# A change to a kernel

A Trainium2 kernel in raw Bass. Each change is traced through the code before it is run; then its result is given, and at the end why.

## The inputs

From the reference program:

~~~python
D_MODEL = 1024
BATCH = 1
SEQ = 256
DEPTH = 2
EPS = 1e-6
RET_HEADS = 4
RET_DK = 128
RET_DV = 128
RET_CHUNK = 128
ROPE_BASE = 10000.0
DA_PATTERNS = ((128, 1), (512, 4), (2048, 16))
DA_HEADS_PER_GROUP = 4
DA_HEADS = DA_HEADS_PER_GROUP * len(DA_PATTERNS)
DA_DH = 64
ML_HEADS = 4
ML_DK = 64
ML_DV = 128
ML_CHUNK = 128
ML_CONV = 4
D_FF = 2816
N_EXPERTS = 8
TOP_K = 2
D_FF_EXPERT = 3584
SPLIT_SIZES = (RET_HEADS * RET_DK, RET_HEADS * RET_DK, RET_HEADS * RET_DV, RET_HEADS * RET_DV,
               DA_HEADS * DA_DH, DA_HEADS * DA_DH, DA_HEADS * DA_DH,
               ML_HEADS * ML_DK, ML_HEADS * ML_DK, ML_HEADS * ML_DV, ML_HEADS * ML_DV, ML_HEADS, ML_HEADS,
               D_MODEL, D_MODEL, D_MODEL)
P_IN = sum(SPLIT_SIZES)
kernel_name = 'hybrid_gated_retention_dilattn_mlstm_moe'
_drawn_inputs = setup_inputs
def setup_inputs(seed: int = 0) -> dict:
    key = jax.random.key(seed)
    ks = jax.random.split(key, 24)
    f32 = jnp.float32
    def nrm(k, shape, scale):
        return jax.random.normal(k, shape, f32) * scale
    n_dense = (DEPTH + 1) // 2
    n_moe = DEPTH // 2
    ret_w = RET_HEADS * RET_DV
    da_out = DA_HEADS_PER_GROUP * DA_DH
    ml_w = ML_HEADS * ML_DV
    return {
        'x': nrm(ks[0], (BATCH, SEQ, D_MODEL), 1.0),
        'norm1_w': 1.0 + nrm(ks[1], (DEPTH, D_MODEL), 0.05),
        'w_in': nrm(ks[2], (DEPTH, D_MODEL, P_IN), D_MODEL ** -0.5),
        'ret_norm_w': 1.0 + nrm(ks[3], (DEPTH, ret_w), 0.05),
        'da_q_norm_w': 1.0 + nrm(ks[4], (DEPTH, DA_DH), 0.05),
        'da_k_norm_w': 1.0 + nrm(ks[5], (DEPTH, DA_DH), 0.05),
        'ml_conv_w': nrm(ks[6], (DEPTH, ML_CONV, 2 * ML_HEADS * ML_DK), ML_CONV ** -0.5),
        'ml_i_bias': nrm(ks[7], (DEPTH, ML_HEADS), 0.1),
        'ml_f_bias': jnp.linspace(3.0, 6.0, ML_HEADS, dtype=f32)[None, :] + nrm(ks[8], (DEPTH, ML_HEADS), 0.1),
        'ml_norm_w': 1.0 + nrm(ks[9], (DEPTH, ml_w), 0.05),
        'w_br_ret': nrm(ks[10], (DEPTH, ret_w, D_MODEL), ret_w ** -0.5),
        'w_br_da': nrm(ks[11], (DEPTH, da_out, D_MODEL), da_out ** -0.5),
        'w_br_ml': nrm(ks[12], (DEPTH, ml_w, D_MODEL), ml_w ** -0.5),
        'w_out': nrm(ks[13], (DEPTH, D_MODEL, D_MODEL), D_MODEL ** -0.5),
        'norm2_w': 1.0 + nrm(ks[14], (DEPTH, D_MODEL), 0.05),
        'ffn_w_gate': nrm(ks[15], (n_dense, D_MODEL, D_FF), D_MODEL ** -0.5),
        'ffn_w_up': nrm(ks[16], (n_dense, D_MODEL, D_FF), D_MODEL ** -0.5),
        'ffn_w_down': nrm(ks[17], (n_dense, D_FF, D_MODEL), D_FF ** -0.5),
        'moe_w_router': nrm(ks[18], (n_moe, D_MODEL, N_EXPERTS), D_MODEL ** -0.5),
        'moe_b_router': nrm(ks[19], (n_moe, N_EXPERTS), 0.01),
        'moe_w_gate': nrm(ks[20], (n_moe, N_EXPERTS, D_MODEL, D_FF_EXPERT), D_MODEL ** -0.5),
        'moe_w_up': nrm(ks[21], (n_moe, N_EXPERTS, D_MODEL, D_FF_EXPERT), D_MODEL ** -0.5),
        'moe_w_down': nrm(ks[22], (n_moe, N_EXPERTS, D_FF_EXPERT, D_MODEL), D_FF_EXPERT ** -0.5),
    }
def setup_inputs(seed=0):
    import zlib
    import numpy as np
    out = dict(_drawn_inputs(seed))
    spreads = {}
    factors = {'da_q_norm_w': 7.983, 'da_k_norm_w': 4.295, 'ml_i_bias': 64.0, 'moe_b_router': 3.716}
    for name, (base, spread) in spreads.items():
        noise = np.random.default_rng([zlib.crc32(name.encode()), seed]).standard_normal(out[name].shape)
        drawn = base * np.exp(spread * noise) if base else spread * noise
        out[name] = __import__('jax').numpy.asarray(drawn.astype(out[name].dtype))
    for name, factor in factors.items():
        out[name] = (out[name] * factor).astype(out[name].dtype)
    return out
~~~

## The kernel

This version passes the check below. Parts that the changes do not touch are left out, as marked.

~~~python
from contextlib import ExitStack
import math
import numpy as np
import concourse.bass as bass
from concourse import mybir
F32 = mybir.dt.float32
F32R = mybir.dt.float32r
I32 = mybir.dt.int32
ALU = mybir.AluOpType
ACT = mybir.ActivationFunctionType
AX = mybir.AxisListType.X
P = 128
D = 1024
KD = D // P
S = 256
TT = S // P
# ... lines 17 to 26 left out
NE, FE = 8, 3584
C = 512
SLOT = 4 * C
KH = KD // 2
BLK = 3 * P
GATES = 2 * MH
# ... lines 33 to 52 left out
A_SLOTS = 2 + 2 * N_LOOP + 6 + 2 * N_G + 2 + 1 + 2 + 4
F_CHUNKS = FF // C
F_SLOTS = 6 * (F_CHUNKS + 1)
E_CHUNKS = FE // C
E_SLOTS = 6 * E_CHUNKS
F_TILES = TT * (F_CHUNKS + 1)
# ... lines 59 to 61 left out
EXTRA = TT * S // P - 1
ITEMS = NE + EXTRA
FEW = 3
FEW_LANES = 6
WIDE = 2 * C
HC = P // 2
E_LANES = tuple(s % 4 for s in range(4)) + tuple(s % 3 for s in range(6)) + tuple(s % 4 for s in range(E_SLOTS - 10))
E_HEAD, E_PAIR = 10, 2 * ROUND
CAP = P
# ... lines 71 to 80 left out
CONST = {}
SMALL = {}
def _place(table, parts):
    at = 0
# ... lines 85 to 93 left out
def build(nc, a):
    with ExitStack() as ctx:
# ... lines 96 to 99 left out
        def over(place, name, shape, dt, at=0):
            return nc.alloc_sbuf_tensor_at("sb_" + name, shape, dt, offset=home[place] + at)
        def sem(name):
            return ctx.enter_context(nc.semaphore(name))
# ... lines 104 to 113 left out
        ahi = sb("ahi", [P, 4, S], F32R)
        alo = sb("alo", [P, 4, S], F32R)
# ... lines 116 to 122 left out
        eid = sb("eid", [1, 16], I32)
        idx = sb("idx", [P, 12 + ITEMS], I32)
        ps = ctx.enter_context(nc.psum_tensor("ps", [P, 8, 512], F32))
        tok_rows = nc.dram_tensor("tok_rows_dram", [S, D], F32).ap()
        ml_rows = nc.dram_tensor("ml_rows_dram", [MH, S], F32).ap()
        out_rows = nc.dram_tensor("out_rows_dram", [ITEMS * P, D], F32).ap()
# ... lines 129 to 133 left out
        ysb = over("w4a", "ysb", [P, D], F32)
        yhi = over("w4a", "yhi", [P, D], F32R)
        ylo = over("w4b", "ylo", [P, D], F32R)
        spread = over("rows", "spread", [P, S], F32R)
        def con(name):
            return const[:, CONST[name][0]:CONST[name][1]]
        def par(name, at, n=1):
            return small[:, SMALL[name][0] + at:SMALL[name][0] + at + n]
        zf = z[:, :, :].rearrange("p t n -> p (t n)")
        ident, tri, ones, iota = con("ident"), con("tri"), con("ones"), con("iota")
# ... lines 144 to 147 left out
        def stat(at, n):
            return st[:, at:at + n]
# ... lines 150 to 167 left out
        tokf, rest = stat(364, TT), stat(370, TT)
        cnt, big, rank = stat(372, 8), stat(380, 8), stat(388, 8)
        eidf = stat(396, 16)
# ... lines 171 to 188 left out
        at = 2 * TT * C
        pick = spare[:, at:at + TT * CAP].rearrange("p (t n) -> p t n", t=TT)
        at_decay = CONST["decay"][0]
        rows_of = (w1t, const[:, at_decay:at_decay + TT * D].rearrange("p (t d) -> p t d", t=TT))
# ... lines 193 to 199 stand in the diff
        def ranked(at, n):
            return const[:, at_rank + at:at_rank + at + n]
        places_of = ranked(0, 2 * NE)
        room, runs, key = ranked(16, NE), ranked(24, NE), ranked(32, NE)
# ... lines 204 to 209 stand in the diff
        few_t = (act_sb[:, 1, :].rearrange("p (b n) -> p b n", b=4),
                 sil_sb[:, 1, 0:C // 2].rearrange("p (b n) -> p b n", b=2))
        ml_value = z[:, :, Z_MV:Z_MO].rearrange("p t (h n) -> p t h n", n=MDV + 1)
        ml_sum = ps[:, 4:8, 0:2 * (MDV + 1)].rearrange("p b (c n) -> p b c n", n=MDV + 1)
        router = ahi[:, 0, 0:KD * 2 * NE].rearrange("p (k c e) -> p k c e", c=2, e=NE)
        logit_rows, fold = w4a[0:2 * NE, 0, 0:S], stat(340, NE)[0:2 * NE]
        raw_a = [sem(f"raw_a{i}") for i in range(6)]
        raw_b = [sem(f"raw_b{i}") for i in range(RING_B)]
        hi_done = sem("hi_done")
        split = sem("split")
        narrow_hi, narrow_lo = sem("narrow_hi"), sem("narrow_lo")
        total_in, mean_ok, root_ok, half_ok = sem("total_in"), sem("mean_ok"), sem("root_ok"), sem("half_ok")
        used = sem("used")
        ident_in, consts_in, x_in, out_done = sem("ident_in"), sem("consts_in"), sem("x_in"), sem("out_done")
        x_more, raw_second = sem("x_more"), sem("raw_second")
        small_in, raw_first, hi_first, lo_first = sem("small_in"), sem("raw_first"), sem("hi_first"), sem("lo_first")
        dve_chain = sem("dve_chain")
        x_rest = sem("x_rest")
# ... lines 228 to 237 left out
        rot_step = sem("rot_step")
        rqk_t, rqk_sb, rsc_mm, rsc_sb, rpv_mm, rpv_sq, ro_out = (
            sem(n) for n in ("rqk_t", "rqk_sb", "rsc_mm", "rsc_sb", "rpv_mm", "rpv_sq", "ro_out"))
        dsq, dsum, dn_ok = sem("dsq"), sem("dsum"), sem("dn_ok")
        dqk_t, dqk_sb, dsc_mm, dsc_sb, dexp, dp_t, dp_sb, dpv_mm, dpv_sb = (
            sem(n) for n in ("dqk_t", "dqk_sb", "dsc_mm", "dsc_sb", "dexp", "dp_t", "dp_sb", "dpv_mm", "dpv_sb"))
        dln, dlse, dwt, do_out = sem("dln"), sem("dlse"), sem("dwt"), sem("do_out")
        ml_stored, spread_in, mdw_in, mdw, msc_mm, msc_sb, mpv_mm, mh_sb, msq, mo_out = (
            sem(n) for n in ("ml_stored", "spread_in", "mdw_in", "mdw", "msc_mm", "msc_sb", "mpv_mm", "mh_sb", "msq", "mo_out"))
        ot_t, ot_hi, ot_lo, br_half, br_out = (sem(n) for n in ("ot_t", "ot_hi", "ot_lo", "br_half", "br_out"))
        sig_ok, x_end = sem("sig_ok"), sem("x_end")
        silu, a_ok, a_t, a_hi, a_lo, d_out = (sem(n) for n in ("silu", "a_ok", "a_t", "a_hi", "a_lo", "d_out"))
        router_mm, logit_sb, x_quarter, gather_pair = (
            sem(n) for n in ("router_mm", "logit_sb", "x_quarter", "gather_pair"))
        lg_mm, lg_e, lg_d, sel_ok, cnt_mm, rank_ok, route_ok = (
            sem(n) for n in ("lg_mm", "lg_e", "lg_d", "sel_ok", "cnt_mm", "rank_ok", "route_ok"))
        pick_ok, gather_mm, gt_hi, gt_lo, y_ok = (
# ... lines 255 to 265 stand in the diff
        def gathered(j, k):
            if first_item(j):
                return ps[:, (5, 6, 7, 2)[k // 2], k % 2 * P:(k % 2 + 1) * P]
            return ps[:, 5 + k // KH, k % KH * P:(k % KH + 1) * P]
        def number(layer, phase, s, r=0):
            at = layer * (A_SLOTS + F_SLOTS) + (A_SLOTS if phase == "B" else 0) + s
# ... lines 272 to 285 left out
        def wait_lo(eng, layer, phase, s, r=0):
            eng.wait_ge(split, number(layer, phase, s, r) + 1)
# ... lines 288 to 296 left out
        def hi_of(act, layer, phase, s, r=0):
# ... lines 298 to 301 left out
            if phase == "A" and s // 2 - 1 == Q_THIN:
                raw = raw[:, 0:n].rearrange("p (k n) -> p k n", k=KH)
                hi = whi[:, k, 0:n + KH * GATES].rearrange("p (k n) -> p k n", k=KH)
# ... lines 305 to 308 left out
        def lo_of(dve, layer, phase, s, r=0):
# ... lines 310 to 312 left out
            if phase == "A" and s // 2 - 1 == Q_THIN:
                raw = raw[:, 0:n].rearrange("p (k n) -> p k n", k=KH)
                hi, lo = (w[:, k, 0:n + KH * GATES].rearrange("p (k n) -> p k n", k=KH)
# ... lines 316 to 322 left out
        def e_lane(s):
            k = E_LANES[s % E_SLOTS]
            return (whi[:, k, :], wlo[:, k, :]) if k < RING_L else (whi4[:, :], wlo4[:, :])
# ... lines 326 to 331 left out
        def e_hi_of(act, s, g, r):
            wait_raw(act, s, g)
            if 0 <= s < RING_L and first_item(r):
                act.wait_ge(used, number(1, "B", s) + 1 - RING_L)
            elif s == RING_L and first_item(r):
                wait_lo(act, 1, "A", A_SLOTS - 1)
            else:
                wait_used(act, 1, "B", e_freed(s), r)
            nc.scalar.activation(e_lane(s)[0], ringb[:, s % RING_B, :], ACT.Copy).then_inc(hi_done, 1)
        def e_lo_of(dve, s, r):
            hi, lo = e_lane(s)
            dve.wait_ge(hi_done, number(1, "B", s, r) + 1)
            nc.vector.tensor_tensor(lo, ringb[:, s % RING_B, :], hi.bitcast(F32), ALU.subtract).then_inc(split, 1)
        def few_g(n, b=None):
            return (n + 1 if b is None else b) * E_CHUNKS + n * (E_CHUNKS - 1)
# ... lines 347 to 355 left out
        def wait_few(eng, s, n):
            eng.wait_ge(used_few, n * E_SLOTS + (s + 1))
# ... lines 358 to 386 left out
        def _(sp):
# ... lines 388 to 403 left out
            for layer in range(DEPTH):
# ... lines 405 to 455 left out
                else:
# ... lines 457 to 485 left out
                    def load_item(j, n, few_before, n_before):
# ... lines 487 to 509 left out
                    def load_few(j, n, b):
# ... lines 511 to 532 left out
                        for s in range(4):
                            fetch(32 + s, from_gu(s, slice(3 * WIDE, FE)))
                        for h in range(4):
                            fetch(36 + h, from_d(h, 2 * WIDE), k=2)
# ... lines 537 to 551 stand in the diff
                    sp.wait_ge(x_end, 2 * h + t + 1)
                    sp.dma_start(dst[:, t, h * C:(h + 1) * C], x[:, t, h * C:(h + 1) * C]).then_inc(out_done, 16)
            sp.wait_ge(out_done, 2 * TT * 16)
        @block.gpsimd
        def _(pool):
            def split_router():
# ... lines 558 to 562 left out
                pool.tensor_tensor(nlo, src, nhi.bitcast(F32), ALU.subtract).then_inc(narrow_lo, 1)
# ... lines 564 to 588 left out
            for layer in range(DEPTH):
                inverse_root(rstd2, ss2, D, rstd_ok)
                if layer == 0:
                    pool.wait_ge(table_clear, 1)
                    pool.dma_start(table.rearrange("(p i) o -> p (i o)", i=ITEMS), idx_all).then_inc(table_zero, 16)
                inverse_root(drs, dss, DH, root_ok)
                if layer == 0:
# ... lines 596 to 603 stand in the diff
                if layer == DEPTH - 1:
# ... lines 605 to 612 left out
            def link(ins):
                links[0] += 1
                ins.then_inc(pool_chain, 1)
                pool.wait_ge(pool_chain, links[0])
# ... lines 617 to 635 left out
            first_of, more_of = places_of[:, 0:NE], places_of[:, NE:]
            big = sums[:, 0, NE:]
            pool.wait_ge(rank_ok, 1)
# ... lines 639 to 653 stand in the diff
            link(pool.tensor_tensor(item_, pos, per_token(selx), ALU.mult))
            link(pool.tensor_tensor(item_, item_, per_token(first_of), ALU.add))
            link(pool.tensor_tensor(pos, pos, per_token(room), ALU.mult))
            link(pool.tensor_tensor(pos, posx, pos, ALU.subtract))
            link(pool.tensor_scalar(rowx, item_, float(CAP), None, ALU.mult))
# ... lines 659 to 663 left out
            link(pool.tensor_tensor(early, slotg[:, 0, :], slotg[:, 1, :], ALU.subtract))
            link(pool.tensor_scalar(late, early, 0.0, None, ALU.is_gt))
            link(pool.tensor_scalar(early, late, -1.0, 1.0, ALU.mult, ALU.add))
            low_then_high(slotx, slotg[:, 0, :], slotg[:, 1, :])
# ... lines 668 to 678 stand in the diff
            pool.tensor_tensor(rest, rest, slotg[:, 1, :], ALU.mult).then_inc(rest_ok, 1)
# ... lines 680 to 689 left out
            link(pool.tensor_scalar(found, found, 0.0, None, ALU.is_equal))
            for c in range(2):
                m = pool.tensor_tensor(found[:, :, c * NE:(c + 1) * NE], found[:, :, c * NE:(c + 1) * NE],
                                       iota[:, 0:NE].unsqueeze(1).to_broadcast([P, ITEMS, NE]), ALU.mult)
# ... lines 694 to 701 stand in the diff
            pool.dma_start(idx_all, table.rearrange("(p i) o -> p (i o)", i=ITEMS)).then_inc(table_rows, 16)
            pool.wait_ge(table_rows, 16)
# ... lines 704 to 742 stand in the diff
                    pool.indirect_dma_start(rows_of[c][:, t, :], None, out_rows,
# ... lines 744 to 751 left out
        def _(pe):
            def mm3(out, lh, ll, rh, rl, start, stop):
                nc.tensor.matmul(out, lh, rh, start=start, stop=False)
                nc.tensor.matmul(out, ll, rh, start=False, stop=False)
                return nc.tensor.matmul(out, lh, rl, start=False, stop=stop)
            def mm(out, l, r, start=True, stop=True):
                return nc.tensor.matmul(out, l, r, start=start, stop=stop)
# ... lines 759 to 761 left out
            def product(layer, phase, s, r, banks, lhs, rows0, first, last, n=C, k=KH, mid=None, ready=None,
# ... lines 763 to 768 left out
                hi = whi[:, ln, 0:k * n].rearrange("p (k n) -> p k n", k=k)
                lo = wlo[:, ln, 0:k * n].rearrange("p (k n) -> p k n", k=k)
# ... lines 771 to 801 left out
            for layer in range(DEPTH):
# ... lines 803 to 1129 left out
                def e_product(s, r, bank, item=None):
                    for h in range(2):
# ... lines 1132 to 1134 left out
                        hi, lo = (w.rearrange("p (k n) -> p k n", k=KH) for w in e_lane(s + h))
# ... lines 1136 to 1154 left out
                def e_down(s, n, r, h, at=0, first=False, last=False):
                    pe.wait_ge(a_lo, n + (F_TILES + 1))
                    wait_lo(pe, 1, "B", s + h, r)
                    hi, lo = (w.rearrange("p (k n) -> p k n", k=2) for w in e_lane(s + h))
                    for half in range(2):
                        for kk in range(2):
                            k = 2 * h + kk
                            m = mm3(ps[:, 3 + half, :], ahi[:, k, at:at + CAP], alo[:, k, at:at + CAP],
                                    hi[:, kk, half * C:(half + 1) * C], lo[:, kk, half * C:(half + 1) * C],
                                    first and k == 0, last and k == 3)
                    m.then_inc(used, 1)
# ... lines 1166 to 1174 left out
                def turn_gathered(n):
                    pe.wait_ge(tok_in, n * 16)
                    for k in range(KD):
                        m = turn(gathered(n, k), tok[:, k * P:(k + 1) * P])
                        if k % KH == KH - 1:
                            m.then_inc(gather_mm, 1)
                def turn_picks():
                    pe.wait_ge(late_pick, 1)
# ... lines 1183 to 1209 stand in the diff
                        if first and q * kn % KH == 0:
                            pe.wait_ge((gt_hi, gt_lo)[q * kn // KH], j * 2 + 4)
# ... lines 1212 to 1218 left out
                        m.then_inc(used_few, 1)
                def few_gate(s, j, n, g, ch, wide=True, first=False):
                    pe.wait_ge(silu, ch + F_TILES)
                    few_product(s, j, n, g, 0, wide, first)
                def few_up(s, j, n, g, ch, wide=True):
                    pe.wait_ge(a_ok, ch + F_TILES)
                    few_product(s, j, n, g, 1, wide)
                def few_turn(ch, wide=True):
                    pe.wait_ge(a_ok, ch + (F_TILES + (2 if wide else 1)))
                    pe.wait_ge(a_hi, ch + F_TILES)
                    pe.wait_ge(a_lo, ch + F_TILES)
# ... lines 1230 to 1234 left out
                def few_down(s, n, g, ch, h, wide=True, first=False, last=False):
                    pe.wait_ge(a_hi, ch + (F_TILES + (2 if wide else 1)))
                    pe.wait_ge(a_lo, ch + (F_TILES + (2 if wide else 1)))
                    pe.wait_ge(*few_signal(s + h, n, g))
                    w = few_place(s + h).rearrange("p (k n) -> p k n", k=2)
                    for kk in range(2):
                        part, b = (h // 2, h % 2 * 2 + kk) if wide else (h, kk)
                        for c in range(2):
# ... lines 1243 to 1249 stand in the diff
                    for w in range(1, 3):
                        s = (0, 8, 20)[w]
                        few_gate(s, j, n, g, n0 + 2 * w)
                        few_turn(n0 + 2 * w - 2)
                        few_up(s + 4, j, n, g, n0 + 2 * w)
                        for h in range(4):
# ... lines 1256 to 1262 stand in the diff
                    few_turn(n0 + 6, wide=False)
                    for h in range(2, 4):
# ... lines 1265 to 1271 stand in the diff
                    def e_round(s, n, r, first=False):
                        e_gate(s, n, r)
# ... lines 1274 to 1278 left out
                    if first_item(j):
                        e_round(E_HEAD, n0 + 2, r0)
                        turn_picks()
                        e_round(E_HEAD + ROUND, n0 + 3, r0)
                    with pe.Fori(1 if first_item(j) else 0, (E_CHUNKS - 3) // 2) as i:
                        for c in range(2):
                            e_round(E_HEAD + c * ROUND, i * 2 + n0 + 2 + c, i * 2 + r0)
# ... lines 1286 to 1315 stand in the diff
                for b in banks:
                    act.wait_ge(done, dcount + b + 1)
# ... lines 1318 to 1324 left out
            nc.scalar.activation(root[:, 0:1], root[:, 64:65], ACT.Copy).then_inc(table_in, 1)
            act.wait_ge(small_in, 16)
            for layer in range(DEPTH):
# ... lines 1328 to 1330 left out
                if layer == 0:
# ... lines 1332 to 1341 left out
                    for k, done in enumerate((hi_first, hi_done)):
                        cols = slice(k * (SLOT // 2), (k + 1) * (SLOT // 2))
# ... lines 1344 to 1543 left out
                def e_hi(n, at=0):
                    act.wait_ge(a_t, n + (F_TILES + 1))
                    nc.scalar.activation(ahi[:, :, at:at + CAP], ps[:, 2, :].rearrange("p (k c) -> p k c", k=4),
                                         ACT.Copy).then_inc(a_hi, 1)
# ... lines 1548 to 1591 left out
                def few_silu(s, n, ch, wide=True):
                    cols = C if wide else C // 2
# ... lines 1594 to 1601 left out
                def few_turned_last(ch):
                    act.wait_ge(a_t, ch + (F_TILES + 1))
                    nc.scalar.activation(few_t[1][:, 0, :], ps[:, 2, 0:P], ACT.Copy).then_inc(a_hi, 1)
                def few_item(j, n):
                    n0 = j * E_CHUNKS
                    few_silu(3, n, n0)
                    few_silu(11, n, n0 + 2)
                    few_turned(n0)
                    few_silu(23, n, n0 + 4)
                    few_turned(n0 + 2)
                    few_silu(33, n, n0 + 6, wide=False)
                    few_turned(n0 + 4)
                def edge(j, b, g1, stored=0, few_next=False):
                    n1, r1 = j * E_CHUNKS + E_CHUNKS, b * E_CHUNKS + E_CHUNKS
                    if few_next:
                        few_tokens(j + 1)
                    else:
                        wait_used(act, 1, "B", -5, r1)
                        gathered_hi(j + 1)
                    e_hi_of(act, -1, g1, r1)
                    e_hi(n1 - 1, at=CAP)
                    if not few_next:
                        for s in range(3):
                            e_hi_of(act, s, g1, r1)
                    y_out(-1, r1, j, stored)
                    if not few_next:
# ... lines 1628 to 1634 stand in the diff
                        e_hi_of(act, s, g1, r1)
                    wait_few(act, E_SLOTS - 1, n)
                    act.wait_ge(rows_out, (j + n) * 16)
                    nc.scalar.activation(ysb[:, 0:C], ps[:, 3, :], ACT.Copy).then_inc(y_ok, 1)
                    for s in range(2, 4):
                        e_hi_of(act, s, g1, r1)
                gathered_hi(0)
# ... lines 1642 to 1670 stand in the diff
            chained = [0]
            def link(ins):
                chained[0] += 1
                ins.then_inc(dve_chain, 1)
                dve.wait_ge(dve_chain, chained[0])
# ... lines 1676 to 1687 left out
            def minus_hi(out, src, scale, hi):
                if scale is None:
                    return V.tensor_tensor(out, src, hi.bitcast(F32), ALU.subtract)
                return V.scalar_tensor_tensor(out=out, in0=src, scalar=scale, in1=hi.bitcast(F32),
                                              op0=ALU.mult, op1=ALU.subtract)
# ... lines 1693 to 1703 left out
            for layer in range(DEPTH):
# ... lines 1705 to 1709 left out
                if layer == 0:
                    dve.wait_ge(x_in, 16)
                    dve.wait_ge(small_in, 16)
                    raw, hi, lo = raw_slot(0, "A", 0), whi[:, 0, :].bitcast(F32), wlo[:, 0, :]
                    turned_lo(0, norm1, (0,))
                    for k in range(KH // 2):
                        dve.wait_ge(hi_first, k + 1)
                        cols = slice(k * C, (k + 1) * C)
# ... lines 1718 to 1722 left out
                    for k, (made, done) in enumerate(((hi_first, lo_first), (hi_done, split))):
                        dve.wait_ge(made, (KH // 2 + 1, 2)[k])
                        cols = slice(k * (SLOT // 2), (k + 1) * (SLOT // 2))
# ... lines 1726 to 2146 left out
                def e_lo(n, at=0):
                    dve.wait_ge(a_hi, n + (F_TILES + 1))
                    minus_hi(alo[:, :, at:at + CAP], ps[:, 2, :].rearrange("p (k c) -> p k c", k=4), None,
                             ahi[:, :, at:at + CAP]).then_inc(a_lo, 1)
# ... lines 2151 to 2158 left out
                def add_rows(c):
                    dve.wait_ge(rest_ok, 1)
                    dve.wait_ge(slot_in, 2 * TT * 16)
                    for t in range(TT):
                        V.scalar_tensor_tensor(out=x[:, t, :], in0=rows_of[c][:, t, :],
                                               scalar=rest[:, t:t + 1] if c else slotg[:, 0, t:t + 1],
                                               in1=x[:, t, :], op0=ALU.mult, op1=ALU.add).then_inc(row_sum, 1)
                def e_round(s, n, r):
                    e_lo_of(dve, s + 4, r)
                    e_lo(n - 1)
# ... lines 2169 to 2175 stand in the diff
                    e_mult(3, n0, r0)
                    for s in range(6, 8):
                        e_lo_of(dve, s, r0)
                    e_round(4, n0 + 1, r0)
                    for s in range(E_HEAD + 1, E_HEAD + 4):
                        e_lo_of(dve, s, r0)
                    with dve.Fori(0, (E_CHUNKS - 3) // 2) as i:
                        for c in range(2):
                            s = E_HEAD + c * ROUND
# ... lines 2185 to 2192 stand in the diff
                    dve.wait_ge(gather_mm, j * 2 + 2)
                    for k in range(KH, KD):
                        m = V.tensor_scalar(few_x[:, k, :], gathered(j, k)[:, 0:HC], par("norm2", KD + k), None,
# ... lines 2196 to 2198 left out
                def few_mult(s, n, ch, wide=True):
                    cols = C if wide else C // 2
                    wait_few(dve, s, n)
                    dve.wait_ge(silu, ch + (F_TILES + (2 if wide else 1)))
                    dve.wait_ge(a_t, ch + F_TILES)
                    V.tensor_tensor(act_sb[:, 0, 0:cols], sil_sb[:, 0, 0:cols], ps[:, 1, 0:cols],
                                    ALU.mult).then_inc(a_ok, 2 if wide else 1)
                def few_turned(ch):
                    dve.wait_ge(a_t, ch + (F_TILES + 2))
                    V.tensor_copy(few_t[0][:, 2:4, :], ps[:, 7, 0:2 * P].rearrange("p (b n) -> p b n",
                                                                                   b=2)).then_inc(a_lo, 2)
# ... lines 2210 to 2221 stand in the diff
                def edge(j, b, few_next=False):
                    n1, r1 = j * E_CHUNKS + E_CHUNKS, b * E_CHUNKS + E_CHUNKS
                    if few_next:
                        e_lo_of(dve, -1, r1)
                        few_tokens(j + 1)
                    else:
                        e_lo_tokens(j + 1)
                    e_lo(n1 - 1, at=CAP)
                    for s in range(-1, -1 if few_next else 4):
                        e_lo_of(dve, s, r1)
                def few_edge(j, b):
                    few_turned_last(j * E_CHUNKS + (E_CHUNKS - 1))
                    e_lo_tokens(j + 1)
                    for s in range(4):
                        e_lo_of(dve, s, b * E_CHUNKS)
                e_lo_tokens(0)
                for s in range(2, 4):
# ... lines 2239 to 2267 stand in the diff
                    v = x[:, k % TT, k // TT * C:(k // TT + 1) * C]
                    V.scalar_tensor_tensor(out=v, in0=ps[:, bank, :], scalar=slotg[:, 1, k % TT:k % TT + 1], in1=v,
                                           op0=ALU.mult, op1=ALU.add).then_inc(x_end, 1)
def _constants():
    f = np.float32
    c = np.zeros((P, N_CONST), f)
    def put(name, v):
        lo, hi = CONST[name]
        c[:v.shape[0], lo:hi] = v.reshape(v.shape[0], -1)
    put("ident", np.eye(P, dtype=f))
    half = RDV // 2
# ... lines 2279 to 2297 left out
def _small(w):
    s = np.zeros((P, N_SMALL), np.float32)
    def put(name, v):
        lo, hi = SMALL[name]
# ... lines 2302 to 2329 left out
~~~

## The check

Each version is built for the chip and then run in the instruction-level simulator with its race detector on. The run must end, and the outputs must be finite and agree with the reference within bounds. A version can fail by a data race, a semaphore race, a deadlock, NaN or inf, wrong values, a read of memory that it has not written, or a refusal by the build. The simulator fills memory that was never written with NaN and refuses most reads of bytes that still belong to an earlier tile.

## Change 1, to the kernel above

~~~diff
--- before.py
+++ after.py
@@ -193,7 +193,6 @@
         slot_row = [[idx[:, c * TT + t:c * TT + t + 1] for t in range(TT)] for c in range(2)]
         tok_id = [idx[:, 2 * TT + t:2 * TT + t + 1] for t in range(TT)]
         table_row = [[idx[:, 6 + c * TT + t:7 + c * TT + t] for t in range(TT)] for c in range(2)]
-        idx_last = idx[:, 11:12]
         idx_now, idx_all = idx[:, 10:11], idx[:, 12:12 + ITEMS]
         tok = w1t[:, 0, :]
         at_rank = CONST["mlmask"][0]
@@ -204,6 +203,8 @@
         fewer = ranked(40, (NE - 1) * (NE - 1)).rearrange("p (a b) -> p a b", b=NE - 1)
         order = ranked(92, NE - 1)
         sums = ranked(100, 3 * 2 * NE).rearrange("p (s n) -> p s n", n=2 * NE)
+        third, other = stat(76, NE - 1), stat(84, NE - 1)
+        top = stat(92, 1)
         found = ranked(148, ITEMS * 2 * NE).rearrange("p (i n) -> p i n", n=2 * NE)
         at_few = at_decay + TT * D
         few_x = const[:, at_few:at_few + KD * HC].rearrange("p (k n) -> p k n", k=KD)
@@ -255,11 +256,11 @@
             sem(n) for n in ("pick_ok", "gather_mm", "gt_hi", "gt_lo", "y_ok"))
         table_clear, table_zero, table_out, table_rows, slots_ok, tok_stored = (
             sem(n) for n in ("table_clear", "table_zero", "table_out", "table_rows", "slots_ok", "tok_stored"))
-        idx_ok, tok_in, rows_filled, rows_out, passed, spread_t, spread_sb, y_part = (
-            sem(n) for n in ("idx_ok", "tok_in", "rows_filled", "rows_out", "passed", "spread_t", "spread_sb", "y_part"))
+        idx_ok, tok_in, rows_filled, rows_out, passed, spread_t, spread_sb = (
+            sem(n) for n in ("idx_ok", "tok_in", "rows_filled", "rows_out", "passed", "spread_t", "spread_sb"))
         y_hi, y_lo, scat_mm, slot_in, row_sum = sem("y_hi"), sem("y_lo"), sem("scat_mm"), sem("slot_in"), sem("row_sum")
         pool_chain, late_pick, rest_ok = sem("pool_chain"), sem("late_pick"), sem("rest_ok")
-        used_few, swapped = sem("used_few"), sem("swapped")
+        used_few = sem("used_few")
         raw_few = [sem(f"raw_few{i}") for i in range(FEW_LANES)]
         def first_item(j):
             return isinstance(j, int) and j == 0
@@ -537,15 +538,13 @@
                         for h in range(2):
                             fetch(E_SLOTS - 2 + h, from_d(h, 3 * WIDE), k=2)
                     sp.wait_ge(route_ok, 1)
-                    before = sp.value_load(eid[0:1, 15:16], min_val=NE - 2 - FEW, max_val=ITEMS - 2 - FEW)
-                    last = before + (FEW + 1)
+                    large = sp.value_load(eid[0:1, 15:16], min_val=NE - 1 - FEW, max_val=ITEMS - 1 - FEW)
                     with sp.Fori(0, FEW - 1) as n:
                         load_few(n * 2 + 1, n, n + 1)
                         load_item(n * 2 + 2, n + 1, True, n)
-                    with sp.Fori(2 * FEW, last) as j:
-                        load_item(j, j - FEW, False, j - (FEW + 1))
-                    load_few(2 * FEW - 1, FEW - 1, before + 1)
-                    load_item(last, before + 1, True, FEW - 1)
+                    with sp.Fori(2 * FEW - 1, large + FEW) as j:
+                        load_item(j, j - (FEW - 1), False, j - FEW)
+                    load_few(large + FEW, FEW - 1, large + 1)
             dst = a["out"].rearrange("b (t p) d -> p (b t) d", p=P)
             for h in range(2):
                 for t in range(TT):
@@ -596,8 +595,8 @@
                     for k in range((ITEMS - NE + 1) // TT):
                         pool.dma_start(out_rows[(NE - 1) * P + k * S:(NE - 1) * P + (k + 1) * S, :],
                                        a["x"].rearrange("b s d -> (b s) d")).then_inc(rows_filled, 16)
-                    pool.dma_start(out_rows[P:(2 * FEW + 1) * P, :].rearrange("(n u p) d -> u n p d", u=4, p=HC)[1],
-                                   a["x"].rearrange("b (n p) d -> (b n) p d", p=HC)[0:FEW]).then_inc(rows_filled, 16)
+                    pool.dma_start(out_rows[P:(2 * FEW - 1) * P, :].rearrange("(n u p) d -> u n p d", u=4, p=HC)[1],
+                                   a["x"].rearrange("b (n p) d -> (b n) p d", p=HC)[0:FEW - 1]).then_inc(rows_filled, 16)
                 inverse_root(rrs, rss, RDV, root_ok)
                 spread_rows(layer)
                 inverse_root(mrs, mss, MDV, root_ok)
@@ -639,15 +638,22 @@
             link(pool.tensor_scalar(runs[:, 1:], order, FEW - 0.5, None, ALU.is_gt))
             pool.tensor_scalar(room[:, 1:], runs[:, 1:], float(CAP - HC), float(HC), ALU.mult, ALU.add)
             pool.tensor_scalar(first_of[:, 1:], order, 2.0, 1.0, ALU.mult, ALU.add)
-            link(pool.tensor_scalar(runs[:, 1:], runs[:, 1:], 2.0 * FEW - 1.0, None, ALU.mult))
+            pool.tensor_scalar(third, order, FEW - 1.0, None, ALU.is_equal)
+            pool.tensor_scalar(other, order, float(FEW), None, ALU.is_equal)
+            link(pool.tensor_scalar(order, order, 1.0, None, ALU.add))
+            link(pool.tensor_tensor(runs[:, 1:], runs[:, 1:], order, ALU.mult))
             link(pool.tensor_tensor(first_of[:, 1:], first_of[:, 1:], runs[:, 1:], ALU.subtract))
-            link(pool.tensor_scalar(first_of[:, 1:], first_of[:, 1:], float(NE - 1), None, ALU.min))
+            link(pool.tensor_tensor(first_of[:, 1:], first_of[:, 1:], other, ALU.subtract))
             link(pool.tensor_tensor(big, cnt, room, ALU.subtract))
             link(pool.tensor_scalar(big, big, 0.5, None, ALU.is_gt))
             link(pool.tensor_tensor(sums[:, 1, NE:], big, sums[:, 0, NE - 1:2 * NE - 1], ALU.add))
             link(pool.tensor_tensor(sums[:, 2, NE:], sums[:, 1, NE:], sums[:, 1, NE - 2:2 * NE - 2], ALU.add))
             link(pool.tensor_tensor(rank, sums[:, 2, NE:], sums[:, 2, NE - 4:2 * NE - 4], ALU.add))
-            link(pool.tensor_scalar(rank, rank, float(NE - 1), None, ALU.add))
+            link(pool.tensor_scalar(rank, rank, NE - 2.0, None, ALU.add))
+            link(pool.tensor_scalar(top, rank[:, NE - 1:NE], 1.0, None, ALU.add))
+            link(pool.tensor_tensor(other, top.to_broadcast([P, NE - 1]), first_of[:, 1:], ALU.subtract))
+            link(pool.tensor_tensor(other, other, third, ALU.mult))
+            link(pool.tensor_tensor(first_of[:, 1:], first_of[:, 1:], other, ALU.add))
             pool.tensor_tensor(pos, posx, per_token(room), ALU.subtract)
             link(pool.tensor_tensor(selx, rank, first_of, ALU.subtract))
             link(pool.tensor_scalar(pos, pos, -0.5, None, ALU.is_gt))
@@ -668,11 +674,13 @@
             low_then_high(slotg, v12[:, :, 3], v12[:, :, 2])
             pool.tensor_copy(idx[:, 0:2 * TT], slotx.rearrange("p c t -> p (c t)"))
             pool.tensor_copy(idx[:, 6:6 + 2 * TT], slott.rearrange("p c t -> p (c t)")).then_inc(slots_ok, 1)
-            link(pool.tensor_scalar(rest[:, 0:1], rank[:, NE - 1:NE], float(CAP), None, ALU.mult))
+            link(pool.tensor_scalar(rest[:, 0:1], top, float(CAP), None, ALU.mult))
             link(pool.tensor_tensor(tokf, slotx[:, 1, :], rest[:, 0:1].to_broadcast([P, TT]), ALU.subtract))
             pool.wait_ge(gather_mm, 2)
             for t in range(TT):
-                m = pool.tensor_scalar(pick[:, t, :], iota, tokf[:, t:t + 1], None, ALU.is_equal)
+                for c in range(2):
+                    m = pool.tensor_scalar(pick[:, t, c * HC:(c + 1) * HC], iota[:, 0:HC], tokf[:, t:t + 1], None,
+                                           ALU.is_equal)
             m.then_inc(late_pick, 1)
             link(pool.tensor_scalar(rest, tokf, -0.5, None, ALU.is_gt))
             link(pool.tensor_scalar(rest, rest, -1.0, 1.0, ALU.mult, ALU.add))
@@ -694,8 +702,7 @@
             link(m)
             for n in (8, 4, 2):
                 link(pool.tensor_tensor(found[:, :, 0:n], found[:, :, 0:n], found[:, :, n:2 * n], ALU.add))
-            pool.tensor_copy(eidf[:, 14:15], rank[:, NE - 1:NE])
-            pool.tensor_scalar(eidf[:, 15:16], rank[:, NE - 1:NE], FEW + 1.0, None, ALU.subtract)
+            pool.tensor_scalar(eidf[:, 15:16], top, float(FEW), None, ALU.subtract)
             link(pool.tensor_tensor(eidf[:, 0:ITEMS].unsqueeze(2), found[:, :, 0:1], found[:, :, 1:2], ALU.add))
             pool.tensor_copy(eid[:, :], eidf[0:1, :]).then_inc(route_ok, 1)
             pool.wait_ge(table_out, 2 * TT * 16)
@@ -704,39 +711,31 @@
             pool.wait_ge(tok_stored, 16)
             pool.wait_ge(rows_filled, (ITEMS - NE + 1) // TT * 16 + 16)
             pool.wait_ge(route_ok, 1)
-            before = pool.value_load(eid[0:1, 15:16], min_val=NE - 2 - FEW, max_val=ITEMS - 2 - FEW)
-            last = before + (FEW + 1)
+            large = pool.value_load(eid[0:1, 15:16], min_val=NE - 1 - FEW, max_val=ITEMS - 1 - FEW)
+            last = large + FEW
             def wait_then(sem_, value):
                 pool.wait_ge(sem_, value)
                 pool.sem_inc(passed, 1)
-            pool.tensor_copy(idx_last, idx[:, bass.ds(last + 12, 1)]).then_inc(swapped, 1)
-            pool.wait_ge(swapped, 1)
-            pool.tensor_copy(idx[:, bass.ds(last + 12, 1)], idx[:, 12 + 2 * FEW - 1:12 + 2 * FEW]).then_inc(swapped, 1)
-            pool.wait_ge(swapped, 2)
-            def fetch_next(j, of):
+            def fetch_next(j):
                 wait_then(gather_mm, j * 2 + 2)
-                pool.tensor_copy(idx_now, of).then_inc(idx_ok, 1)
+                pool.tensor_copy(idx_now, idx[:, bass.ds(j + 13, 1)]).then_inc(idx_ok, 1)
                 wait_then(idx_ok, j + 1)
                 pool.indirect_dma_start(tok, None, tok_rows, at_rows(idx_now)).then_inc(tok_in, 16)
                 wait_then(y_ok, j + 1)
-            def tokens_of(item):
-                return idx[:, bass.ds(item + 12, 1)]
-            def store(j, item, of):
-                fetch_next(j, of)
-                pool.dma_start(out_rows[bass.ds(item * P, P), :], ysb[:, :]).then_inc(rows_out, 16)
-            def store_few(j, item, of):
-                fetch_next(j, of)
+            def store(j):
+                fetch_next(j)
+                pool.dma_start(out_rows[bass.ds(j * P, P), :], ysb[:, :]).then_inc(rows_out, 16)
+            def store_few(j):
+                fetch_next(j)
                 for c in range(2):
-                    pool.dma_start(out_rows[bass.ds(item * P, HC), c * C:(c + 1) * C],
+                    pool.dma_start(out_rows[bass.ds(j * P, HC), c * C:(c + 1) * C],
                                    ysb[c * HC:(c + 1) * HC, 0:C]).then_inc(rows_out, 16)
             with pool.Fori(0, FEW - 1) as n:
-                store(n * 2, n * 2, tokens_of(n * 2 + 1))
-                store_few(n * 2 + 1, n * 2 + 1, tokens_of(n * 2 + 2))
-            store(2 * FEW - 2, 2 * FEW - 2, tokens_of(2 * FEW))
-            with pool.Fori(2 * FEW, last) as j:
-                store(j - 1, j, tokens_of(j + 1))
-            store_few(before + FEW, 2 * FEW - 1, idx_last)
-            wait_then(rows_out, last * 16 + FEW * 16)
+                store(n * 2)
+                store_few(n * 2 + 1)
+            with pool.Fori(2 * FEW - 2, last) as j:
+                store(j)
+            wait_then(rows_out, last * 16 + (FEW - 1) * 16)
             wait_then(gather_mm, last * 2 + 2)
             for c in range(2):
                 for t in range(TT):
@@ -1183,27 +1182,18 @@
                     for t in range(TT):
                         m = turn(ps[:, 7, t * P:(t + 1) * P], pick[:, t, :])
                     m.then_inc(spread_t, 1)
-                def e_down_last(s, n, r):
-                    pe.wait_ge(a_lo, n + (F_TILES + 1))
-                    for half in range(2):
-                        for h in range(2):
-                            if half == 0:
-                                wait_lo(pe, 1, "B", s + h, r)
-                            hi, lo = (w.rearrange("p (k n) -> p k n", k=2) for w in e_lane(s + h))
-                            for kk in range(2):
-                                k = 2 * h + kk
-                                m = mm3(ps[:, 3 + half, :], ahi[:, k, CAP:2 * CAP], alo[:, k, CAP:2 * CAP],
-                                        hi[:, kk, half * C:(half + 1) * C], lo[:, kk, half * C:(half + 1) * C],
-                                        False, k == 3)
-                        m.then_inc(y_part, 1)
                 def scatter():
                     pe.wait_ge(spread_sb, 1)
-                    for k, bank in enumerate((5, 6, 7, 2)):
-                        if k % TT == 0:
-                            pe.wait_ge(y_lo, k // TT + 1)
-                        half, to = slice(k // TT * C, (k // TT + 1) * C), spread[:, k % TT * P:(k % TT + 1) * P]
-                        mm(ps[:, bank, :], to, yhi[:, half], stop=False)
-                        mm(ps[:, bank, :], to, ylo[:, half], start=False).then_inc(scat_mm, 1)
+                    pe.wait_ge(y_hi, 1)
+                    banks = (5, 6, 7, 2)
+                    for k, bank in enumerate(banks):
+                        rows_ = slice(k // TT * HC, (k // TT + 1) * HC)
+                        mm(ps[:, bank, :], spread[rows_, k % TT * P:(k % TT + 1) * P], yhi[rows_, 0:C], stop=False)
+                    pe.wait_ge(y_lo, 1)
+                    for k, bank in enumerate(banks):
+                        rows_ = slice(k // TT * HC, (k // TT + 1) * HC)
+                        mm(ps[:, bank, :], spread[rows_, k % TT * P:(k % TT + 1) * P], ylo[rows_, 0:C],
+                           start=False).then_inc(scat_mm, 1)
                 def few_product(s, j, n, g, bank, wide, first=False):
                     kn, cols = (2, C) if wide else (KH, C // 2)
                     for q in range(KD // kn):
@@ -1243,7 +1233,7 @@
                             m = mm(ps[c * HC:(c + 1) * HC, 3, :], few_t[0 if wide else 1][:, b, part * HC:(part + 1) * HC],
                                    w[:, kk, c * C:(c + 1) * C], first and h == kk == 0, last and h == kk == 1)
                     m.then_inc(used_few, 1)
-                def few_item(j, n, b):
+                def few_item(j, n, b, more=True):
                     n0, g = j * E_CHUNKS, few_g(n, b)
                     few_gate(0, j, n, g, n0, first=True)
                     few_up(4, j, n, g, n0)
@@ -1256,7 +1246,8 @@
                             few_down(s + 8, n, g, n0 + 2 * w - 2, h, first=w == 1)
                     few_gate(32, j, n, g, n0 + 6, wide=False)
                     few_turn(n0 + 4)
-                    turn_gathered(j + 1)
+                    if more:
+                        turn_gathered(j + 1)
                     few_up(34, j, n, g, n0 + 6, wide=False)
                     for h in range(2):
                         few_down(36, n, g, n0 + 4, h)
@@ -1265,7 +1256,7 @@
                         few_down(36, n, g, n0 + 4, h)
                     for h in range(2):
                         few_down(40, n, g, n0 + 6, h, wide=False, last=True)
-                def item(j, b, more=True):
+                def item(j, b):
                     n0, r0 = j * E_CHUNKS, b * E_CHUNKS
                     e_gate(0, n0, r0, j)
                     e_up(2, n0, r0)
@@ -1286,30 +1277,25 @@
                     s, n = E_SLOTS - 8, n0 + (E_CHUNKS - 1)
                     e_gate(s, n, r0)
                     e_turn(n - 1)
-                    if more:
-                        turn_gathered(j + 1)
+                    turn_gathered(j + 1)
                     e_up(s + 2, n, r0)
                     e_down(s + 4, n - 1, r0, 0)
                     e_turn(n)
                     e_down(s + 4, n - 1, r0, 1)
-                    if more:
-                        for h in range(2):
-                            e_down(s + 6, n, r0, h, at=CAP, last=True)
-                    else:
-                        e_down_last(s + 6, n, r0)
-                        scatter()
+                    for h in range(2):
+                        e_down(s + 6, n, r0, h, at=CAP, last=True)
                 pe.wait_ge(tok_ok, TT)
                 gather()
                 item(0, 0)
                 pe.wait_ge(route_ok, 1)
-                before = pe.value_load(eid[0:1, 15:16], min_val=NE - 2 - FEW, max_val=ITEMS - 2 - FEW)
+                large = pe.value_load(eid[0:1, 15:16], min_val=NE - 1 - FEW, max_val=ITEMS - 1 - FEW)
                 with pe.Fori(0, FEW - 1) as n:
                     few_item(n * 2 + 1, n, n + 1)
                     item(n * 2 + 2, n + 1)
-                with pe.Fori(2 * FEW - 1, before + FEW) as j:
+                with pe.Fori(2 * FEW - 1, large + FEW) as j:
                     item(j, j - (FEW - 1))
-                few_item(before + FEW, FEW - 1, before + 1)
-                item(before + (FEW + 1), before + 1, more=False)
+                few_item(large + FEW, FEW - 1, large + 1, more=False)
+                scatter()
         @block.scalar
         def _(act):
             def turned_hi(n, done, dcount, scale, banks):
@@ -1628,7 +1614,7 @@
                         e_hi_of(act, 3, g1, r1)
                 def few_edge(j, n, b):
                     n1, r1 = j * E_CHUNKS + E_CHUNKS, b * E_CHUNKS
-                    g1 = few_g(n, b) + (E_CHUNKS - 1)
+                    g1 = few_g(n) + (E_CHUNKS - 1)
                     gathered_hi(j + 1)
                     few_turned_last(n1 - 1)
                     for s in range(2):
@@ -1642,29 +1628,23 @@
                 e_hi_of(act, 3, 0, 0)
                 item(0, 0, 0)
                 act.wait_ge(route_ok, 1)
-                before = act.value_load(eid[0:1, 15:16], min_val=NE - 2 - FEW, max_val=ITEMS - 2 - FEW)
-                last = before + (FEW + 1)
+                large = act.value_load(eid[0:1, 15:16], min_val=NE - 1 - FEW, max_val=ITEMS - 1 - FEW)
+                last = large + FEW
                 with act.Fori(0, FEW - 1) as n:
                     edge(n * 2, n, few_g(n), n, few_next=True)
                     few_item(n * 2 + 1, n)
                     few_edge(n * 2 + 1, n, n + 1)
                     item(n * 2 + 2, n + 1, few_g(n) + (E_CHUNKS - 1))
-                with act.Fori(2 * FEW - 1, before + FEW) as j:
+                with act.Fori(2 * FEW - 1, last) as j:
                     g0 = few_g(FEW - 1, j - (FEW - 1))
                     edge(j - 1, j - FEW, g0, FEW - 1)
                     item(j, j - (FEW - 1), g0)
-                edge(before + (FEW - 1), before, few_g(FEW - 1, before + 1), FEW - 1, few_next=True)
-                few_item(before + FEW, FEW - 1)
-                few_edge(before + FEW, FEW - 1, before + 1)
-                g0 = few_g(FEW - 1, before + 1) + (E_CHUNKS - 1)
-                item(before + (FEW + 1), before + 1, g0)
-                n1 = last * E_CHUNKS + E_CHUNKS
-                e_hi_of(act, -1, g0 + E_CHUNKS, (before + 2) * E_CHUNKS)
-                e_hi(n1 - 1, at=CAP)
-                act.wait_ge(rows_out, last * 16 + FEW * 16)
-                for half in range(2):
-                    act.wait_ge(y_part, half + 1)
-                    nc.scalar.activation(yhi[:, half * C:(half + 1) * C], ps[:, 3 + half, :], ACT.Copy).then_inc(y_hi, 1)
+                edge(large + (FEW - 1), large, few_g(FEW - 1, large + 1), FEW - 1, few_next=True)
+                few_item(last, FEW - 1)
+                few_turned_last(last * E_CHUNKS + (E_CHUNKS - 1))
+                wait_few(act, E_SLOTS - 1, FEW - 1)
+                act.wait_ge(rows_out, last * 16 + (FEW - 1) * 16)
+                nc.scalar.activation(yhi[:, 0:C], ps[:, 3, :], ACT.Copy).then_inc(y_hi, 1)
         @block.vector
         def _(dve):
             V = nc.vector
@@ -2169,7 +2149,7 @@
                     e_lo_of(dve, s + 5, r)
                     e_lo_of(dve, s + 6, r)
                     e_mult(s + 3, n, r)
-                def item(j, b, more=True):
+                def item(j, b):
                     n0, r0 = j * E_CHUNKS, b * E_CHUNKS
                     e_lo_of(dve, 4, r0)
                     e_lo_of(dve, 5, r0)
@@ -2185,8 +2165,6 @@
                             e_round(s, i * 2 + n0 + 2 + c, i * 2 + r0)
                             for k in range(7, 10):
                                 e_lo_of(dve, s + k, i * 2 + r0)
-                    if not more:
-                        add_rows(0)
                     s = E_SLOTS - 8
                     e_round(s, n0 + (E_CHUNKS - 1), r0)
                 def few_tokens(j):
@@ -2210,12 +2188,16 @@
                 def few_turned_last(ch):
                     dve.wait_ge(a_t, ch + (F_TILES + 1))
                     V.tensor_copy(few_t[1][:, 1, :], ps[:, 7, 0:P]).then_inc(a_lo, 1)
-                def few_item(j, n):
+                def few_item(j, n, more=True):
                     n0 = j * E_CHUNKS
                     few_mult(7, n, n0)
                     few_turned(n0)
                     few_mult(15, n, n0 + 2)
                     few_turned(n0 + 2)
+                    if not more:
+                        add_rows(0)
+                        dve.wait_ge(row_sum, TT)
+                        add_rows(1)
                     few_mult(27, n, n0 + 4)
                     few_turned(n0 + 4)
                     few_mult(35, n, n0 + 6, wide=False)
@@ -2239,29 +2221,21 @@
                     e_lo_of(dve, s, 0)
                 item(0, 0)
                 dve.wait_ge(route_ok, 1)
-                before = dve.value_load(eid[0:1, 15:16], min_val=NE - 2 - FEW, max_val=ITEMS - 2 - FEW)
-                last = before + (FEW + 1)
+                large = dve.value_load(eid[0:1, 15:16], min_val=NE - 1 - FEW, max_val=ITEMS - 1 - FEW)
+                last = large + FEW
                 with dve.Fori(0, FEW - 1) as n:
                     edge(n * 2, n, few_next=True)
                     few_item(n * 2 + 1, n)
                     few_edge(n * 2 + 1, n + 1)
                     item(n * 2 + 2, n + 1)
-                with dve.Fori(2 * FEW - 1, before + FEW) as j:
+                with dve.Fori(2 * FEW - 1, last) as j:
                     edge(j - 1, j - FEW)
                     item(j, j - (FEW - 1))
-                edge(before + (FEW - 1), before, few_next=True)
-                few_item(before + FEW, FEW - 1)
-                few_edge(before + FEW, before + 1)
-                item(before + (FEW + 1), before + 1, more=False)
-                n1 = last * E_CHUNKS + E_CHUNKS
-                e_lo(n1 - 1, at=CAP)
-                e_lo_of(dve, -1, (before + 2) * E_CHUNKS)
-                dve.wait_ge(row_sum, TT)
-                add_rows(1)
-                for half in range(2):
-                    dve.wait_ge(y_hi, half + 1)
-                    cols = slice(half * C, (half + 1) * C)
-                    minus_hi(ylo[:, cols], ps[:, 3 + half, :], None, yhi[:, cols]).then_inc(y_lo, 1)
+                edge(large + (FEW - 1), large, few_next=True)
+                few_item(last, FEW - 1, more=False)
+                few_turned_last(last * E_CHUNKS + (E_CHUNKS - 1))
+                dve.wait_ge(y_hi, 1)
+                minus_hi(ylo[:, 0:C], ps[:, 3, :], None, yhi[:, 0:C]).then_inc(y_lo, 1)
                 dve.wait_ge(row_sum, 2 * TT)
                 for k, bank in enumerate((5, 6, 7, 2)):
                     dve.wait_ge(scat_mm, k + 1)
~~~

### Trace

1. The hunks, in order.
   - Views: `idx_last` goes. `third`, `other`, `top` appear at st columns 76–82, 84–90 and 92.
   - Semaphores: `y_part` and `swapped` go.
   - SP: loop bounds, and the last few item is loaded last.
   - Pool fill: rows P to (2·FEW−1)·P.
   - Pool routing: `order`, `runs`, `first_of`, `rank`, `top`.
   - Pool picks: two 64-column halves, measured from `top`.
   - eidf: Pool no longer writes column 14, and column 15 comes from `top`.
   - Pool stores: natural item order, no swap of idx columns.
   - PE: `e_down_last` goes, `scatter` uses 64-row halves, the tail is `few_item` with `more=False`.
   - Act and DVE: the tail is a few item, and `add_rows` moves into it.

2. Routing numbers. `order` holds 0..6 for experts 1..7. Before the product, `runs` is 1 for order ≥ 3, and `first_of = 2*order+1`. After `order+1`, order 3 gives 7−4=3, less `other`=1, so 2. Order 4 gives 9−5=4, order 5 gives 5, order 6 gives 6. Few orders 0, 1, 2 give 1, 3, 5. The third one then gets top−5 added, which makes it `top`. With expert 0 at item 0, items 0..6 are each taken once. The dropped `min` has nothing left to clip.

3. Extras. `rank` is now the inclusive sum of `big` plus NE−2=6, so extras take items 7, 8, 9 and `top` = 7+k with k at most 3, ITEMS being 11. Column 15 is top−3 = 4+k, from 4 to 7. The declared range NE−1−FEW=4 to ITEMS−1−FEW=7 matches. `last` = large+3 = top. The masking of `rank` for experts without an extra is in left-out lines. The old numbering also needed it, because its unmasked 7 equalled an expert's place.

4. Does the in-place `order+1` damage `third` and `other`, which are unlinked readers just ahead of it on Pool? Every operand is per partition, and each Pool core serves its own partitions in order, as the Trainium skill's GPSIMD page says. By that page no core overtakes its own reads on the chip; whether the race detector accepts the unlinked overwrite is a separate question. `other` is read only after further links, so its write is done too. `top` is linked before each use. Whether another live value sits at st 76..92 is not printed.

5. Slot choice. `selx` = rank−first_of follows the linked final `first_of`. It is negative for the third expert, but selx·1+first_of still gives rank. The third smallest of seven counts is at most 512/5 = 102, below 64+128. `low_then_high` puts the larger row in `slotx[:,1]`. Because `top` is the largest item, every last-item token has its last-item row there, so `tokf` = row−top·128 lies in 0..63.

6. Fill. Rows 128..639 in groups of 256 with u=1 are rows 192..255 and 448..511, the upper halves of items 1 and 3. Two source blocks `[0:FEW - 1]` match. Items 7..10 are filled by two DMAs, so the unwritten last item is finite when gathered, and `rest`=0 cancels it. The wait is 2·16+16=48, and three DMAs give 48.

7. SP at k=0 (large=4, last=7): few 1, item 2, few 3, item 4, then Fori(5,7) gives items 5 and 6 with b=3, 4, then `load_few(7, 2, 5)`. Normal items before it: 0, 2, 4, 5, 6, which is five. PE runs `item(5,3)`, `item(6,4)`, `few_item(7,2,5)`. Act runs edge(4,2), edge(5,3), then `edge(6,4,few_g(2,5))`. DVE agrees. At k=3 the loop is 5..9, the tail is 10, and b is 8. In `few_edge`, `few_g(n)` equals `few_g(n,n+1)`, the only form still called.

8. Pool stores: 0, few 1, 2, few 3, then Fori(4,last). Item j reads idx column j+13, at most 22 of 23 columns at j=9. `rows_out` reaches 16·last plus 32 for the two few items, equal to `last * 16 + (FEW - 1) * 16` on Pool and Act. The y_ok for item last−1 comes from `y_out` in the edge before the last few item, so Pool's final waits do not depend on that item finishing.

9. Can DVE stall forever in `add_rows(0)` inside the last few item? It needs `slot_in` 64, whose gathers need `rows_out` as above and `gather_mm` last·2+2, made by `turn_gathered(last)` within item last−1. PE, Act and Pool reach both without this DVE point. `row_sum` then gets 2, is waited at 2, and gets 2 more for the final wait of 4. No cycle.

10. The row gathers now overlap the few item. They write `w1t` and the `const` columns from `at_decay` on. `few_x` starts at `at_decay + TT * D`, just past the second buffer. `tok` in `w1t[:,0,:]` was read before the `gather_mm` wait. `few_place` is left out. The edges into a few item skip filling `s` 0..2 and refill them after it, which fits six few lanes in whi and wlo; nothing printed puts one in `w1t`.

11. Final y. `few_down` leaves columns c·512.. on partitions c·64.. of bank 3. Act waits for all used_few slots of n=2 and for `rows_out`, then writes `yhi[:,0:C]` over ysb, whose store has ended. DVE writes `ylo` after `y_hi`, so w4b is idle as well. Columns beyond C are never read.

12. Scatter. `pick` repeats the 64 columns in both halves, all 128 columns are written, and the transpose yields `spread` with both halves equal. For k=0,1 rows 0..63 give output half 0 in banks 5, 6. For k=2,3 rows 64..127 give half 1 in banks 7, 2. Both operands start at the same partition, 0 or 64. Is there a row-tile conflict, which the Trainium skill's PSUM page says raises a collision? Each bank sees only one row tile, in both passes, so none. Bank 2 was read by Act before `y_hi`. Bank 7's DVE read precedes `a_lo`, awaited by the last `few_down`. Banks 5 and 6 held gathered tokens, consumed into `few_x` before the gates.

13. DVE's closing loop maps k to x[:, k%2, half k//2], as the scatter does, and waits `scat_mm` k+1. The product uses `slotg[:,1]`, the later slot's weight.

14. eid: columns 11–13 were already copied without a printed write, and column 14 joins them. Only item numbers up to 10 and column 15 are used in printed lines. A column left unwritten would be a read fault only if st were not initialised, and no printed line shows that.

15. Weighing: counts, banks and item numbering close. The riskiest new access is the slot gather into `w1t` and the `const` columns from `at_decay` on during the last few item, closed by the `gather_mm` wait of last·2+2 and the offset of `few_x`. Remaining doubt lies in the unseen users of st 76..92, the unseen lanes and eidf column 14. The forecast is a pass.

Verdict before the run: it passes the check (chance of passing: 82 in 100).

### Result

The version passed the check. It also gave the right result on a Trainium2 chip.

## Why change 1 passed

A near version failed with a data race:

~~~text
RaceCondition: Single-core race (core 0)
READ(sb_x) without proper synchronization with prior op WRITE(sb_x) which is DVE instruction #977, but this READ is only synchronized with DVE instructions through #975.
Prior Instruction I-11481 : DVE TensorScalarPtr wait:S[slot_in]>=64 out=[dt.float32@sb_x_set:[[2048, 128], [1, 1024]]] in=[dt.float32@sb_w1_set:[[2048, 128], [1, 1024]], dt.float32@sb_st_set+360:[[448, 128], [1, 1]], dt.float32@sb_x_set:[[2048, 128], [1, 1024]]] op0=AluOpType.mult reverse0=False op1=AluOpType.add reverse1=False apply_transpose=False is_tensor_scalar_addr=False is_scalar_tensor_tensor=True is_tensor_tensor_scan=False negate_second_output=False  update:S[row_sum]++1
[cut]
~~~

From that version to this one:

~~~diff
--- before.py
+++ after.py
@@ -2196,6 +2196,7 @@
                     few_turned(n0 + 2)
                     if not more:
-                        for c in range(2):
-                            add_rows(c)
+                        add_rows(0)
+                        dve.wait_ge(row_sum, TT)
+                        add_rows(1)
                     few_mult(27, n, n0 + 4)
                     few_turned(n0 + 4)
~~~

It could most easily have broken in the last few item, where both slot contributions are now added to `x` back to back. `add_rows` reads `x[:, t, :]` and writes it in place. The second call therefore reads what the first wrote, and TT·1024 columns are covered each time. The line that holds is `dve.wait_ge(row_sum, TT)` between `add_rows(0)` and `add_rows(1)`: each instruction adds 1 to `row_sum`, so 2 means both first-pass writes have completed.

The near version looped over `c` without that wait. Its message names DVE #977, I-11481, which writes `sb_x`, takes rows from `sb_w1`, waits `slot_in` ≥ 64 and updates `row_sum`. That is `add_rows(0)` at t=0. The reader is cut; likely it is `add_rows(1)` at t=0, synchronized only through #975.

The rule is that queue order on the Vector engine does not order a read after a write. The message shows the checker enforcing it. The Trainium skill's Vector engine page says the DRAIN does not make such a read safe, but also measured one intervening DVE op removing the staleness. Here t=1 intervenes, so harm from the near version on a chip is unclear and not run.

The kernel before the change had the same wait before its `add_rows(1)`.

The trace in hindsight. The forecast was right. Step 9 came nearest: it counted `row_sum` at 2 and 4, but only as a deadlock question, and never asked whether the second `add_rows` reads `x` written by the first.

Step 10 is false at "skip filling `s` 0..2 and refill them after it". Act and DVE skip 0 to 3. `few_edge` refills 0 to 3 after the first two few items, and nothing refills them after the last.

Left-out lines carried part of steps 3 (masking of `rank`), 8 (`y_out`) and 10 (`few_place`). In step 11 "w4b is idle" was partly assumed.

The pass shows that no fault came from st 76 to 92, the unseen lanes or eidf column 14 in that run.

To carry over. When two in-place Vector passes over one buffer are moved next to each other, check for a semaphore wait on the first pass's completion before the second, and read it as data ordering as well as a count.
